# A change to a kernel

A Trainium2 kernel in Tile for eight cores. Each change is traced through the code before it is run; then its result is given, and at the end why.

## The inputs

From the reference program:

~~~python
D_MODEL = 1024
BATCH = 1
SEQ = 256
DEPTH = 2
D_FF = 2816
D_MIX = D_MODEL
POOL_CH = D_MIX // 2
POOL_WINDOWS = (2, 4, 8, 16)
POOL_GROUPS = len(POOL_WINDOWS)
POOL_GC = POOL_CH // POOL_GROUPS
CONV_CH = D_MIX - POOL_CH
CONV_WIDTH = 31
AB_IN = POOL_CH + 2 * CONV_CH
SGU_CH = D_MIX
SGU_HEADS = 8
SGU_HC = SGU_CH // SGU_HEADS
CHUNK = 128
N_EVEN = (DEPTH + 1) // 2
N_ODD = DEPTH // 2
EPS = 1e-6
kernel_name = "hybrid_pool_conv_sgu_macaron"
_drawn_inputs = setup_float32
def setup_float32(seed: int = 0) -> dict:
    key = jax.random.key(0)
    ks = iter(jax.random.split(key, 32))
    def nrm(shape, scale):
        return jax.random.normal(next(ks), shape, jnp.float32) * scale
    def gain(shape):
        return 1.0 + nrm(shape, 0.05)
    return {
        "x": nrm((BATCH, SEQ, D_MODEL), 1.0),
        "ffn1_norm": gain((DEPTH, D_MODEL)),
        "ffn1_w_in": nrm((DEPTH, D_MODEL, 2 * D_FF), D_MODEL ** -0.5),
        "ffn1_w_out": nrm((DEPTH, D_FF, D_MODEL), D_FF ** -0.5),
        "mix_norm": gain((DEPTH, D_MODEL)),
        "ffn2_norm": gain((DEPTH, D_MODEL)),
        "ffn2_w_in": nrm((DEPTH, D_MODEL, 2 * D_FF), D_MODEL ** -0.5),
        "ffn2_w_out": nrm((DEPTH, D_FF, D_MODEL), D_FF ** -0.5),
        "ab_w_in": nrm((N_EVEN, D_MODEL, AB_IN), D_MODEL ** -0.5),
        "pool_w": nrm((N_EVEN, POOL_GROUPS, POOL_GC, POOL_GC), POOL_GC ** -0.5),
        "pool_b": nrm((N_EVEN, POOL_GROUPS, POOL_GC), 0.02),
        "pool_scale": 0.5 + nrm((N_EVEN, POOL_CH), 0.05),
        "conv_w": nrm((N_EVEN, CONV_WIDTH, CONV_CH), CONV_WIDTH ** -0.5),
        "conv_b": nrm((N_EVEN, CONV_CH), 0.02),
        "conv_ln_g": gain((N_EVEN, CONV_CH)),
        "conv_ln_b": nrm((N_EVEN, CONV_CH), 0.02),
        "ab_w_out": nrm((N_EVEN, D_MIX, D_MODEL), D_MIX ** -0.5),
        "sgu_w_in": nrm((N_ODD, D_MODEL, 2 * SGU_CH), D_MODEL ** -0.5),
        "sgu_ln_g": gain((N_ODD, SGU_CH)),
        "sgu_ln_b": nrm((N_ODD, SGU_CH), 0.02),
        "sgu_w": nrm((N_ODD, SGU_HEADS, CHUNK, CHUNK), CHUNK ** -0.5),
        "sgu_b": 1.0 + nrm((N_ODD, SGU_HEADS, CHUNK), 0.05),
        "sgu_w_out": nrm((N_ODD, SGU_CH, D_MODEL), SGU_CH ** -0.5),
        "final_norm": gain((D_MODEL,)),
    }
def setup_float32(seed=0):
    import zlib
    import numpy as np
    out = dict(_drawn_inputs(seed))
    spreads = {}
    factors = {'pool_b': 7.805,
     'conv_b': 3.172,
     'conv_ln_b': 6.462,
     'sgu_ln_g': 3.727,
     'sgu_ln_b': 8.0,
     'sgu_b': 3.485}
    for name, (base, spread) in spreads.items():
        noise = np.random.default_rng([zlib.crc32(name.encode()), seed]).standard_normal(out[name].shape)
        drawn = base * np.exp(spread * noise) if base else spread * noise
        out[name] = __import__('jax').numpy.asarray(drawn.astype(out[name].dtype))
    for name, factor in factors.items():
        out[name] = (out[name] * factor).astype(out[name].dtype)
    return out
def setup_inputs():
    return {k: jnp.asarray(v).astype(jnp.bfloat16) for k, v in setup_float32(0).items()}
~~~

## The kernel

This version passes the check below. Parts that the changes do not touch are left out, as marked.

~~~python
import ml_dtypes
import numpy as np
import concourse.bass as bass
from concourse import mybir
EIGHT = ("core_a", "core_b", "hbm")
BF = mybir.dt.bfloat16
F32 = mybir.dt.float32
AF = mybir.ActivationFunctionType
OP = mybir.AluOpType
D, FF, FS = 1024, 2816, 352
MT = [128, 128, 96]
EPS = 1e-6
WINDOWS = (2, 4, 8, 16)
def input_shard_spec():
    return {
        "ffn1_w_out": (None, EIGHT, None),
        "ffn2_w_out": (None, EIGHT, None),
        "sgu_w": (None, EIGHT, None, None),
        "sgu_w_out": (None, EIGHT, None),
        "sgu_ln_g": (None, EIGHT),
        "sgu_ln_b": (None, EIGHT),
        "sgu_b": (None, EIGHT, None),
# ... lines 23 to 43 left out
def kernel(tc, ins, outs):
    nc = tc.nc
    E = mybir.EngineType
# ... lines 47 to 49 left out
    sel_np = np.tile(np.eye(16, dtype=np.float32), (8, 1))
    st2_np = np.tile(np.eye(64, dtype=np.float32), (2, 1)) * 0.5
# ... lines 52 to 55 left out
    with tc.sbuf_pool(name="sb", bufs=1) as P, tc.sbuf_pool(name="wk", bufs=2) as W, \
            tc.psum_pool(name="ps", bufs=1) as PP:
        def psum(tag, shape, dt=F32):
            return PP.tile(shape, dt, tag=tag, name="ps_" + tag, bufs={"g": 3, "u": 2}.get(tag, 1))
        recv_a2a, recv_ag, recv_st, recv_rt = {}, {}, {}, {}
        shared = []
        for h in range(2):
            for l in range(6):
                for n in range(2):
                    recv_a2a[h, l, n] = P.tile([128, 512], BF, name=f"ra{h}{l}{n}")
                    recv_ag[h, l, n] = P.tile([128, 128, 4], BF, name=f"rg{h}{l}{n}")
                    shared += [recv_a2a[h, l, n][:], recv_ag[h, l, n][:]]
                recv_rt[h, l] = P.tile([128, 1], F32, name=f"rt{h}{l}")
                shared.append(recv_rt[h, l][:])
            for m in range(2):
                recv_st[h, m] = P.tile([128, 8, 6], F32, name=f"rs{h}{m}")
                shared.append(recv_st[h, m][:])
        n_cc = 2 * (6 * 5 + 2)
        xt = [P.tile([128, D], BF, name=f"xt{h}") for h in range(2)]
        xown = P.tile([32, D], BF, name="xown")
        consts = P.tile([128, 224], BF, name="consts")
        ident = consts[:, 0:128]
        sel = {1.0: consts[:, 128:144], 0.5: consts[:, 144:160]}
        st2 = consts[:, 160:224]
        prmA = P.tile([16, 128], BF, name="prmA")
        prm0 = P.tile([40, 128], BF, name="prm0")
        prm1 = P.tile([32, 128], BF, name="prm1")
        band = P.tile([128, 3, 128], BF, name="band")
        win, wout = {}, {}
        for l in (0, 2, 3, 5):
            win[l] = P.tile([128, 8, 2, FS], BF, name=f"win{l}")
            wout[l] = P.tile([128, 3, D], BF, name=f"wout{l}")
        wab = P.tile([128, 8, 192], BF, name="wab")
        wabo_p = P.tile([128, D], BF, name="wabo_p")
        wabo_c = P.tile([64, D], BF, name="wabo_c")
        poolw = P.tile([64, 128], BF, name="poolw")
        wsg = P.tile([128, 8, 2, 128], BF, name="wsg")
        wsgo = P.tile([128, D], BF, name="wsgo")
        sgw = P.tile([128, 128], BF, name="sgw")
        sgb_row = P.tile([1, 128], BF, name="sgb_row")
        sgbb = P.tile([128, 128], BF, name="sgbb")
        convb_row = P.tile([1, 64], BF, name="convb_row")
        ones_col = P.tile([128, 1], BF, name="ones_col")
        ones_row = P.tile([1, 128], BF, name="ones_row")
        warm = P.tile([128, 512], BF, name="warm")
        mhalf = P.tile([128, 1], F32, name="mhalf")
        gvA = P.tile([128, 16], F32, name="gvA")
        gvec = P.tile([128, 40], F32, name="gvec")
        gv1 = P.tile([128, 32], F32, name="gv1")
        pbh = P.tile([128, 1], F32, name="pbh")
        gbuf = P.tile([128, 288], BF, name="gbuf")
        cdiag = P.tile([128, 16, 64], BF, name="cdiag")
        wT = P.tile([128, 128], BF, name="wT")
        tsg = P.tile([128, 128], F32, name="tsg")
        junk = P.tile([128, 1], F32, name="junk")
        SP = nc.sync
        ACT = nc.scalar
        def ffn_src(l):
            i, nm = {0: (0, "ffn1"), 2: (0, "ffn2"), 3: (1, "ffn1"), 5: (1, "ffn2")}[l]
            return ins[nm + "_w_in"][i], ins[nm + "_w_out"][i]
        def dma(o, i):
            return SP.dma_start(out=o, in_=i)
        def load_win(l, k):
            src = ffn_src(l)[0][k * 128:(k + 1) * 128, :].rearrange("p (g f) -> p g f", g=2)
            return dma(win[l][:, k, :, :], src[:, :, bass.ds(pid * FS, FS)])
        def load_wout(l, j):
            m = MT[j]
            return dma(wout[l][:m, j, :], ffn_src(l)[1][j * 128:j * 128 + m, :])
        def load_wab(lo, sec):
            src = ins["ab_w_in"][0].rearrange("(k p) f -> p k f", p=128)
            return dma(wab[:, :, lo:lo + 64], src[:, :, bass.ds(pid * 64 + sec, 64)])
# ... lines 127 to 142 left out
        def timed(l):
            dur = [.52] * 8 + [.76, .76, .57]
            if l == 4:
                dur = [.36] * 8 + [.76, .18, .05, .18]
            return list(zip(dur, loads_for(l)))
# ... lines 148 to 153 left out
        last_mm = []
        def pe_mm(*a, **k):
            last_mm.append(nc.tensor.matmul(*a, **k))
            return last_mm[-1]
        def pe_tr(*a, **k):
            last_mm.append(nc.tensor.transpose(*a, **k))
            return last_mm[-1]
        def op(eng):
            return lambda d, o, *deps: (eng, d, o, deps)
        PE, DVE, AC, PO, DMA = (op(e) for e in ("PE", "DVE", "ACT", "PO", "DMA"))
        def G(l):
            if l in (0, 3):
                o = {0: 0, 3: 8}[l]
                return gvA[:, o:o + 8]
            o = {1: 0, 2: 16, 4: 8, 5: 24, 6: 32}[l]
            return gvec[:, o:o + 8]
        with tc.manual_schedule(engines={E.PE, E.DVE, E.Activation, E.Pool, E.SP}), \
                tc.collective(replica_groups=groups, shared_outs=shared, sems=n_cc) as cc:
            sem_i = [0]
            def next_sem():
                sem_i[0] += 1
                return cc.sems[sem_i[0] - 1]
            def a2a(dst, src):
                s = next_sem()
                inc = cc.remote_dma_broadcast_einops(
                    dst[:], src[:], remote_sem=s, rearrange="R (S p) f -> S (R p) f")
                cc.wait_inc(s, inc, acquire=[dst[:]])
            def allgather(dst, src, pat):
                s = next_sem()
                inc = cc.remote_dma_broadcast_einops(dst[:], src[:], remote_sem=s, repeat=pat)
                cc.wait_inc(s, inc, acquire=[dst[:]])
            def rsqrt(src, m, tagn):
                r = W.tile([m, 1], F32, name="rs" + tagn, tag="rs" + tagn, bufs=4)
                nc.gpsimd.tensor_tensor(r[:], src, mhalf[:m, :], OP.pow)
                return r
            xn, xres, rtok = {}, {}, {}
            def xk(h, l, k):
                return xn[h, l, k // 4][:, :, k % 4]
            pid = SP.partition_id()
            ACT.dma_start(out=xt[0][:], in_=ins["x"][0, 0:128, :])
            ACT.dma_start(out=prmA[:], in_=ins["ffn1_norm"][:, :].rearrange("l (k p) -> (l k) p", p=128))
            ACT.dma_start(out=consts[:], in_=const_d[:, :])
            nc.vector.memset(warm[:], 0.0)
            nc.vector.memset(mhalf[:], -0.5)
            nc.vector.memset(ones_col[:], 1.0 / 1024.0)
            nc.vector.memset(ones_row[:], 1.0)
# ... lines 200 to 212 left out
            small = [
# ... lines 214 to 223 left out
                (convb_row[:], ins["conv_b"][:, :])]
            for o_, i_ in small[3:] + small[:3]:
                nc.gpsimd.dma_start(out=o_, in_=i_)
            for lo, sec in ((0, 512), (64, 1024), (128, 0)):
                load_wab(lo, sec)
            fill = [0]
            def dummies(dst):
                n, fill[0] = fill[0], 0
                while n > 0:
                    w = min(dst.shape[-1], 128)
                    pe_mm(dst[:, :w], warm[:, 0:128], warm[:, :w], start=True, stop=True)
                    n -= w
            def prm_setupA():
                pt = psum("u", [128, 16], BF)
                pe_tr(pt[:], prmA[:, :], ident[0:16, 0:16])
                nc.vector.tensor_copy(gvA[:], pt[:])
            def prm_setup0():
                pt = psum("u", [128, 40], BF)
                pe_tr(pt[:], prm0[:, :], ident[0:40, 0:40])
                nc.vector.tensor_copy(gvec[:], pt[:])
# ... lines 244 to 251 left out
            def start(h):
                ss = W.tile([128, 1], F32, name="ss")
                sq = W.tile([128, D], BF, name="sqs", bufs=1)
                ACT.activation(sq[:], xt[h][:], AF.Square, accum_out=ss[:])
                pts = []
                for n, tag in ((0, "sel"), (1, "u")):
                    xn[h, 0, n] = P.tile([128, 128, 4], BF, name=f"xn0{h}{n}")
                    pt = psum(tag, [128, 4, 128], BF)
                    pts.append(pt)
                    for b in range(4):
                        pe_tr(pt[:, b, :], xt[h][:, (4 * n + b) * 128:(4 * n + b + 1) * 128], ident)
                nc.vector.tensor_tensor(
                    xn[h, 0, 0][:].rearrange("p t k -> p k t"), pts[0][:],
                    G(0)[:, 0:4].unsqueeze(2).to_broadcast([128, 4, 128]), OP.mult)
                nc.vector.tensor_tensor(
                    xn[h, 0, 1][:].rearrange("p t k -> p k t"), pts[1][:],
                    G(0)[:, 4:8].unsqueeze(2).to_broadcast([128, 4, 128]), OP.mult)
                ms = W.tile([128, 1], F32, name="ms1")
                nc.vector.tensor_scalar(ms[:], ss[:], 1.0 / D, EPS, OP.mult, OP.add)
                rtok[h, 0] = rsqrt(ms[:], 128, "1")
            def start_own():
# ... lines 273 to 275 left out
                for h in range(2):
                    xres[h] = P.tile([128, 8, 16], F32, name=f"xr{h}i")
                    nc.vector.tensor_copy(xres[h][:], pt[:, :, h * 16:(h + 1) * 16])
            def out_steps(h, l, parts):
                po = {}
                def mm(j, last):
                    lhs, rhs = parts(j)
                    for n in range(2):
                        if j == 0:
                            po[n] = psum(f"o{n}", [128, 512])
                            dummies(po[n][:, 0:128])
                        pe_mm(po[n][:], lhs, rhs[:, n * 512:(n + 1) * 512],
                                              start=j == 0, stop=last)
                        if last:
                            sb = W.tile([128, 512], BF, name=f"part{h}{n}")
                            if n == 0:
                                ACT.copy(sb[:], po[n][:])
                            else:
                                nc.vector.tensor_copy(sb[:], po[n][:])
                            a2a(recv_a2a[h, l, n], sb)
                return mm
            def back(h, l):
                st = {}
                sl = sel[1.0 if l in (1, 4) else 0.5]
                def p1(n):
                    if n == 0:
                        st["xnew"] = P.tile([128, 8, 16], F32, name=f"xr{h}{l}")
                        st["sq"] = W.tile([128, 8, 16], BF, name="sq")
                    xnew = st["xnew"]
                    ks = slice(4 * n, 4 * n + 4)
                    pss = psum("sel", [128, 4, 16])
                    dummies(pss[:].rearrange("p a b -> p (a b)"))
                    for b in range(4):
                        pe_mm(pss[:, b, :], recv_a2a[h, l, n][:, b * 128:(b + 1) * 128],
                                         sl, start=True, stop=True)
                    nc.vector.tensor_tensor(xnew[:, ks, :], xres[h][:, ks, :], pss[:], OP.add)
                    xs = P.tile([128, 16, 4], BF, name=f"xsend{h}{l}{n}")
                    nc.vector.tensor_tensor(xs[:].rearrange("p t k -> p k t"), xnew[:, ks, :],
                                            G(l + 1)[:, ks].unsqueeze(2).to_broadcast([128, 4, 16]), OP.mult)
                    allgather(recv_ag[h, l, n], xs, "R p t k -> S p (R t) k")
                    xn[h, l + 1, n] = recv_ag[h, l, n]
                    if n == 1:
                        xres[h] = xnew
                        ACT.activation(st["sq"][:], xnew[:], AF.Square)
                def p2():
                    pst = psum("u", [16, 1])
                    for b in range(8):
                        pe_mm(pst[:], st["sq"][:, b, :], ones_col[:], start=b == 0, stop=b == 7)
                    ms = W.tile([16, 1], F32, name="ms")
                    nc.vector.tensor_scalar(ms[:], pst[:], EPS, None, OP.add)
                    r = rsqrt(ms[:], 16, "16")
                    allgather(recv_rt[h, l], r, "R p o -> S (R p) o")
                    rtok[h, l + 1] = recv_rt[h, l]
                return [("P1a", lambda: p1(0), [PE(.09, "S0", "A0"), DVE(.42, "xs0", "S0"), DMA(.36, "X0", "xs0")]),
                        ("P1b", lambda: p1(1), [PE(.09, "S1", "A1"), DVE(.42, "xs1", "S1"), DMA(.36, "X1", "xs1"),
                                                AC(.2, "sq", "xs1")]),
                        ("P2", p2, [PE(.21, "pst", "sq"), DVE(.07, "ms", "pst"), PO(.51, "pw", "ms"),
                                    DMA(.01, "R", "pw")])]
            def ffn_front(h, l):
                ht = W.tile([128, 3, 128], BF, name=f"ht{h}")
                st = {}
                def proj(c, pt=None):
                    m = MT[c]
                    if pt is None:
                        pt = psum("g", [128, 2, m])
                        dummies(pt[:].rearrange("p g m -> p (g m)"))
                        for k in range(8):
                            pe_mm(pt[:], xk(h, l, k), win[l][:, k, :, c * 128:c * 128 + m],
                                                  start=k == 0, stop=k == 7)
                    s = W.tile([128, 128], BF, name="silu", bufs=4)
                    ACT.activation(s[:, :m], pt[:, 0, :], AF.Silu, scale=rtok[h, l][:])
                    st[c] = (pt, s)
                def tr(c):
                    m = MT[c]
                    pt, s = st[c]
                    hh = W.tile([128, 128], BF, name="hh", bufs=3)
                    nc.vector.scalar_tensor_tensor(hh[:, :m], pt[:, 1, :], rtok[h, l][:], s[:, :m], OP.mult, OP.mult)
                    st["hh", c] = hh
                def tr2(c):
                    m = MT[c]
                    pT = psum("u", [m, 128], BF)
                    pe_tr(pT[:], st["hh", c][:, :m], ident)
                    if c == 1:
                        ACT.copy(ht[:m, c, :], pT[:])
                    else:
                        nc.vector.tensor_copy(ht[:m, c, :], pT[:])
                o = out_steps(h, l, lambda j: (ht[:MT[j], j, :], wout[l][:MT[j], j, :]))
                def first():
                    pts = [psum(t, [128, 2, MT[c]]) for c, t in enumerate("ggg")]
                    for k in range(8):
                        if k == 6:
                            prm_setup1()
                        for c in range(3):
                            pe_mm(pts[c][:], xk(h, l, k), win[l][:, k, :, c * 128:c * 128 + MT[c]],
                                             start=k == 0, stop=k == 7)
                    for c in range(3):
                        proj(c, pts[c])
                fr = []
                for c, d in enumerate((1.05, 1.05, .79)):
                    fr.append((f"C{c}", lambda c=c: proj(c),
                               [PE(d / 2, "ca", "X0"), PE(d / 2, f"c{c}", "X1"), AC(.25, f"s{c}", f"c{c}", "R")]))
                tt = []
                for c in range(3):
                    cp = (AC if c == 1 else DVE)(.15, f"ht{c}", f"tp{c}")
                    tt.append([(f"T{c}", lambda c=c: tr(c), [DVE(.26, f"hh{c}", f"s{c}")]),
                               (f"U{c}", lambda c=c: tr2(c), [PE(.07, f"tp{c}", f"hh{c}"), cp])])
                oo = [("O0", lambda: o(0, False), [PE(.53, "o0", "ht0")]),
                      ("O1", lambda: o(1, False), [PE(.53, "o1", "ht1")]),
                      ("Oy", lambda: o(2, True), [PE(.53, "oy", "ht2"), AC(.48, "p0", "oy"), DVE(.6, "p1", "oy"),
                                                  DMA(.36, "A0", "p0"), DMA(.36, "A1", "p1")])]
                if (h, l) == (0, 0):
                    cf = ("CF", first, [PE(3.5, "c2"), AC(.3, "s0", "c2"), AC(.25, "s1"), AC(.22, "s2")])
                    return [cf, tt[0][0], tt[1][0], tt[0][1], tt[2][0], tt[1][1], tt[2][1]] + oo
                return [fr[0], fr[1], tt[0][0], tt[0][1], fr[2], tt[1][0], tt[1][1], oo[0], tt[2][0], tt[2][1],
                        oo[1], oo[2]]
            utok = {}
            def ab_front(h):
# ... lines 393 to 396 left out
                def proj():
                    pt = psum("g", [128, 192])
                    dummies(pt[:])
                    for k in range(8):
                        pe_mm(pt[:], xk(h, l, k), wab[:, k, :], start=k == 0, stop=k == 7)
                    st["pt"] = pt
                def gate():
                    pt = st["pt"]
                    r = rtok[h, l]
                    rh = W.tile([128, 1], F32, name="rh")
                    nc.vector.tensor_scalar(rh[:], r[:], 0.5, None, OP.mult)
                    th = W.tile([128, 64], F32, name="th")
                    ACT.activation(th[:], pt[:, 64:128], AF.Tanh, scale=rh[:])
                    ar = W.tile([128, 64], F32, name="ar")
                    nc.vector.tensor_scalar(ar[:], pt[:, 0:64], r[:], None, OP.mult)
                    utok[h] = P.tile([128, 64], BF, name=f"utok{h}")
                    ACT.activation(utok[h][:], pt[:, 128:192], AF.Copy, scale=r[:])
                    gt = W.tile([128, 2, 64], BF, name="gt")
                    nc.vector.scalar_tensor_tensor(
                        gt[:], th[:].unsqueeze(1).to_broadcast([128, 2, 64]), 1.0,
                        ar[:].unsqueeze(1).to_broadcast([128, 2, 64]), OP.add, OP.mult)
                    st["gt"] = gt
# ... lines 419 to 423 left out
                def pool():
# ... lines 425 to 430 left out
                    pl = W.tile([64, 128], BF, name="pl")
                    ACT.copy(pl[:], pp[:])
                    st["pl"] = pl
                def conv():
# ... lines 435 to 440 left out
                    bst = P.tile([128, 6], F32, name=f"bst{h}0")
                    nc.vector.bn_stats(bst[:], py[:])
                    allgather(recv_st[h, 0], bst, "R p s -> S p R s")
                    ysb = W.tile([128, 64], F32, name="ysb")
                    ACT.copy(ysb[:], py[:])
                    st["y"] = ysb
                def mix():
                    pm = psum("u", [128, 128])
                    pe_mm(pm[:], poolw[:], st["pl"][:], start=True, stop=True)
                    mp = W.tile([128, 128], BF, name="mp")
                    nc.vector.tensor_scalar(mp[:], pm[:], pbh[:], gv1[:, 1:2], OP.add, OP.mult)
                    st["mp"] = mp
                def ln():
                    mv = W.tile([128, 2], F32, name="mv")
                    nc.vector.bn_aggr(mv[:], recv_st[h, 0][:].rearrange("p r s -> p (r s)"))
                    ve = W.tile([128, 1], F32, name="ve")
                    nc.vector.tensor_scalar(ve[:], mv[:, 1:2], EPS, None, OP.add)
                    r = rsqrt(ve[:], 128, "v")
                    st["ln"] = (mv, r)
                def ln2():
                    mv, r = st["ln"]
                    yn = W.tile([128, 64], BF, name="yn")
                    nc.vector.tensor_scalar(yn[:], st["y"][:], mv[:, 0:1], r[:], OP.subtract, OP.mult)
                    st["yn"] = yn
                def ln3():
                    pt = psum("u", [64, 128], BF)
                    pe_tr(pt[:], st["yn"][:], ident)
                    mc = W.tile([64, 128], BF, name="mc")
                    ACT.activation(mc[:], pt[:], AF.Silu, bias=gv1[0:64, 3:4], scale=gv1[0:64, 2:3])
                    st["mc"] = mc
                o = out_steps(h, l, lambda j: (st["mc"][:], wabo_c[:]) if j else (st["mp"][:], wabo_p[:]))
                return [("C0", proj, [PE(.4, "ca", "X0"), PE(.4, "c0", "X1")]),
                        ("gate", gate, [DVE(.07, "rh", "R"), AC(.2, "th", "c0", "rh"), DVE(.19, "ar", "c0"),
                                        AC(.2, "ut", "c0"), DVE(.2, "gt", "th", "ar")]),
                        ("T", tr, [PE(.07, "tp", "gt"), DVE(.13, "g0", "tp"), AC(.16, "g1", "tp")]),
                        ("conv", conv, [PE(.6, "cv", "g0", "g1"), DVE(.13, "bs", "cv"), DMA(.07, "B", "bs"),
                                        AC(.1, "y", "cv")]),
                        ("pool", pool, [PE(.1, "pp", "ut"), AC(.16, "pl", "pp")]),
                        ("mix", mix, [PE(.07, "pm", "pl"), DVE(.32, "mp", "pm")]),
                        ("ln", ln, [DVE(.12, "mv", "B"), DVE(.07, "ve", "mv"), PO(.51, "rv", "ve")]),
                        ("O0", lambda: o(0, False), [PE(.53, "o0", "mp")]),
                        ("ln2", ln2, [DVE(.22, "yn", "rv")]),
                        ("ln3", ln3, [PE(.07, "yt", "yn"), AC(.34, "mc", "yt")]),
                        ("Oy", lambda: o(1, True), [PE(.53, "oy", "mc"), AC(.48, "p0", "oy"), DVE(.6, "p1", "oy"),
                                                    DMA(.36, "A0", "p0"), DMA(.36, "A1", "p1")])]
            def sgu_setup():
                msk = W.tile([128, 128], BF, name="msk")
                nc.gpsimd.affine_select(msk[:], sgw[:], [[-1, 128]], OP.is_ge, 0.0, base=0, channel_multiplier=1)
                pt = psum("u", [128, 128], BF)
                pe_tr(pt[:], msk[:], ident)
                nc.vector.tensor_copy(wT[:], pt[:])
                p2_ = psum("u", [128, 128])
                pe_mm(p2_[:], sgbb[:], wT[:], start=True, stop=False)
                pe_mm(p2_[:], ones_row[:], sgb_row[:], start=False, stop=True)
                nc.vector.tensor_copy(tsg[:], p2_[:])
            def sgu_front(h):
# ... lines 497 to 504 left out
                def gel():
                    pt = st["pt"]
                    v = W.tile([128, 128], F32, name="v")
                    ACT.activation(v[:], pt[:, 1, :], AF.Gelu, scale=rtok[h, l][:])
                    bst = P.tile([128, 6], F32, name=f"bst{h}1")
                    nc.vector.bn_stats(bst[:], v[:])
                    allgather(recv_st[h, 1], bst, "R p s -> S p R s")
                    u = W.tile([128, 128], BF, name="usg")
# ... lines 513 to 516 left out
                def tu():
                    pT = psum("u", [128, 128], BF)
                    pe_tr(pT[:], st["u"][:], ident)
                    uT = W.tile([128, 128], BF, name="uT")
                    nc.vector.tensor_copy(uT[:], pT[:])
                    st["uT"] = uT
                def ln():
                    mv = W.tile([128, 2], F32, name="mv")
                    nc.vector.bn_aggr(mv[:], recv_st[h, 1][:].rearrange("p r s -> p (r s)"))
                    ve = W.tile([128, 1], F32, name="ve")
                    nc.vector.tensor_scalar(ve[:], mv[:, 1:2], EPS, None, OP.add)
                    st["ln"] = (mv, rsqrt(ve[:], 128, "v"))
                def mixm():
                    mv, r = st["ln"]
                    vn = W.tile([128, 128], BF, name="vn")
                    nc.vector.tensor_scalar(vn[:], st["v"][:], mv[:, 0:1], r[:], OP.subtract, OP.mult)
                    st["vn"] = vn
                def mixn():
                    pm = psum("g", [128, 128])
                    dummies(pm[:])
                    pe_mm(pm[:], st["vn"][:], wT[:], start=True, stop=True)
                    z = W.tile([128, 128], F32, name="z")
                    nc.vector.scalar_tensor_tensor(z[:], pm[:], gv1[:, 4:5], tsg[:], OP.mult, OP.add)
                    zu = W.tile([128, 128], BF, name="zu")
                    nc.vector.tensor_tensor(zu[:], z[:], st["uT"][:], OP.mult)
                    st["zu"] = zu
                o = out_steps(h, l, lambda j: (st["zu"][:], wsgo[:]))
                return [("C0", proj, [PE(.53, "ca", "X0"), PE(.53, "c0", "X1")]),
                        ("gel", gel, [AC(.25, "v", "c0", "R"), DVE(.2, "bs", "v"), DMA(.07, "B", "bs"),
                                      AC(.25 + 1.4 * h, "u", "c0")]),
                        ("tu", tu, [PE(.07, "ut", "u"), DVE(.13, "uT", "ut")]),
                        ("ln", ln, [DVE(.12, "mv", "B"), DVE(.07, "ve", "mv"), PO(.51, "rv", "ve")]),
                        ("vn", mixm, [DVE(.26, "vn", "rv")]),
                        ("mixm", mixn, [PE(.07, "pm", "vn"), DVE(.26, "z", "pm"),
                                        DVE(.2, "zu", "z", "uT")]),
                        ("Oy", lambda: o(0, True), [PE(.53, "oy", "zu"), AC(.48, "p0", "oy"), DVE(.6, "p1", "oy"),
                                                    DMA(.36, "A0", "p0"), DMA(.36, "A1", "p1")])]
            def final(h):
                r = {}
                osb = P.tile([128, D], BF, name=f"osb{h}")
                def one(n):
                    pt = psum(f"o{n}", [128, 4, 128], BF)
                    for b in range(4):
                        pe_tr(pt[:, b, :], xk(h, 6, 4 * n + b), ident)
                    flat = pt[:].rearrange("p a b -> p (a b)")
                    cs = slice(512 * n, 512 * n + 512)
                    if n == 0:
                        nc.vector.tensor_scalar(osb[:, cs], flat, rtok[h, 6][:], None, OP.mult)
                    else:
                        ACT.activation(osb[:, cs], flat, AF.Copy, scale=rtok[h, 6][:])
                    dma(out[0, h * 128:(h + 1) * 128, cs], osb[:, cs])
                return [("F0", lambda: one(0), [PE(.27, "f0", "X0"), DVE(.4, "q0", "f0", "R")]),
                        ("F1", lambda: one(1), [PE(.27, "f1", "X1"), AC(.57, "q1", "f1", "R")])]
            def stream(h):
                s = []
                for l in range(6):
                    if l == 1:
                        f = ab_front(h)
                    elif l == 4:
                        f = sgu_front(h)
                    else:
                        f = ffn_front(h, l)
                    b = back(h, l)
                    if (h, l) == (1, 0):
                        f = [("st1", lambda: start(1), [PE(.55, "st"), DVE(1.3, "xn", "st"), PE(.01, "X0", "xn"),
                                                        AC(1.04, "sq1"), PO(.51, "R", "xn")])] + f
                    if (h, l) == (0, 0):
                        b = [("prm0", prm_setup0, [PE(.05, "pq"), DVE(.1, "pz", "pq")])] + b
                        b = [("own", start_own, [PE(.3, "own")])] + b
                    if (h, l) == (0, 3):
                        f = f[:-1] + [("sg", sgu_setup, [PE(.07, "g1"), DVE(.13, "g2", "g1"), PE(.2, "g3", "g2"),
                                                         DVE(.2, "g4", "g3")])] + f[-1:]
                    if (h, l) == (1, 3):
                        f.append(("tab", lambda: ACT.activation(junk[:], mhalf[:], AF.Gelu), [AC(1.4, "tab")]))
                    s += [(name, l, fn, ops) for name, fn, ops in f + b]
                s += [(name, 6, fn, ops) for name, fn, ops in final(h)]
                return s
            LAT = {("PE", "DVE"): .2, ("PE", "ACT"): .2, ("ACT", "DVE"): .12, ("ACT", "PE"): .12, ("DVE", "PE"): .16,
                   ("DVE", "ACT"): .12, ("DVE", "DVE"): .13, ("DVE", "PO"): .16, ("PO", "DVE"): .1,
                   ("DVE", "DMA"): .13, ("ACT", "DMA"): .13, ("PO", "DMA"): .1, ("DMA", "PE"): .72, ("DMA", "DVE"): .72,
                   ("DMA", "ACT"): .72}
            def simulate(ops, clock, done, floor):
                clock, done = dict(clock), dict(done)
                pe, dmas, first = None, [], None
                for eng, d, o, deps in ops:
# ... lines 602 to 605 left out
                    for x in deps:
                        if x in done:
                            te, et = done[x]
                            t = max(t, te + LAT.get((et, eng), 0.0))
                    if eng == "DMA":
                        clock["PO"] = t + .1
                        t = max(t + .35, clock["DMA"])
                        dmas.append((t, t + d))
                    if first_pe or (pe is None and not any(x[0] == "PE" for x in ops)):
                        pe = t
                    first = t if first is None else min(first, t)
                    clock[eng] = t + d
                    done[o] = (t + d, eng)
                return first, pe, clock, done, dmas
            def plan(streams, forced):
                clock = dict(PE=0.0, DVE=0.0, ACT=0.0, PO=0.0, DMA=0.0)
                pos = [0] * len(streams)
                done = [dict() for _ in streams]
                owner, galloc, steps, exch = None, [], [], []
                while any(pos[h] < len(q) for h, q in enumerate(streams)):
                    cand = []
                    for h, q in enumerate(streams):
                        if pos[h] == len(q) or (forced and forced[0] != h):
                            continue
                        name, l, fn, ops = q[pos[h]]
                        if name[0] in "OF" and owner not in (None, h):
                            continue
                        floor = 0.0
                        ng = {"CF": 3, "C0": 1, "C1": 1, "C2": 1, "conv": 1, "mixm": 1}.get(name, 0)
                        if ng and len(galloc) >= 3:
                            old = galloc[len(galloc) + ng - 4]
                            if old[0] is None:
                                continue
                            floor = old[0] + .2
                        fs, pe, c, dn, dm = simulate(ops, clock, done[h], floor)
                        bias = .3 if name[0] == "P" else 0.0
                        cand.append((fs - bias, l, h, pe, c, dn, dm, ng))
                    _, l, h, pe, c, dn, dm, ng = min(cand, key=lambda x: x[:3])
                    if forced:
                        forced = forced[1:]
                    name, l, fn, ops = streams[h][pos[h]]
                    gap = pe - clock["PE"]
                    dum = 0
                    if gap > .3 and l < 6 and name in ("C0", "C1", "C2", "P1a", "P1b", "O0", "Oy", "conv", "mixm"):
                        dum = int((gap - .2) * 1300)
                    pos[h] += 1
                    clock, done[h] = c, dn
                    exch += dm
                    if name[0] == "O":
                        owner = None if name == "Oy" else h
                    if ng:
                        for i in range(ng):
                            rel = {1: "gate", 4: "gel"}.get(l, f"T{i}" if ng == 3 else "T" + name[1])
                            galloc.append([None if name[0] == "C" else max(c["ACT"], c["DVE"]), h, rel])
                    for gi in galloc:
                        if gi[0] is None and gi[1:] == [h, name]:
                            gi[0] = max(c["ACT"], c["DVE"])
                    steps.append((fn, dum, c["PE"], name, h, l))
                return steps, exch
            def place(steps, exch, loads, t0):
                exch = sorted(exch)
                at = {}
                t = t0
                loads = list(loads)
                ei = 0
                while loads:
                    d = loads[0][0]
                    while ei < len(exch) and exch[ei][1] <= t:
                        ei += 1
                    if ei < len(exch) and exch[ei][0] < t + d + .1:
                        t = exch[ei][1] + .05
                        continue
                    anchor = 0
                    for i, x in enumerate(steps):
                        if x[2] <= t - 1.2 and x[3] != "ln":
                            anchor = i
                    at.setdefault(anchor, []).append(loads.pop(0)[1])
                    t += max(d + .05, .5)
                return at
            def emit(steps, at):
                for i, (fn, dum, *_) in enumerate(steps):
                    fill[0] = dum
                    fn()
                    fill[0] = 0
                    if i in at:
                        mm = last_mm[-1]
                        for ld in at[i]:
                            d = ld()
                            tc.add_manual_dep(
                                d.ins, mm.ins.name,
                                mybir.DependencyInfo(mybir.DependencyClass.Sync, mybir.DependencyReason.DATA),
                                reason="pace")
            pw = psum("o0", [128, 512])
            for _ in range(6):
                pe_mm(pw[:], warm[:, 0:128], warm[:], start=True, stop=True)
            prm_setupA()
            start(0)
            steps, exch = plan([stream(0), stream(1)], [0, 0, 0, 0, 0, 0, 0, 1, 0, 0, 0, 0])
            emit(steps, place(steps, exch, queue, 8.0))
~~~

## The check

Each version is built for the chip and then run in the instruction-level simulator with its race detector on. The run must end, and the outputs must be finite and agree with the reference within bounds. A version can fail by a data race, a semaphore race, a deadlock, NaN or inf, wrong values, a read of memory that it has not written, or a refusal by the build. The simulator fills memory that was never written with NaN and refuses most reads of bytes that still belong to an earlier tile. Tile gives a tile its slot at its first write; tiles of one tag take their slots in the order in which the code first writes them, while other ready work may be reordered; a deadlock over slots is found when the kernel is built. The race detector takes semaphore waits and drains, with what follows from them, as order. Queue order serves between TensorE's matmuls and transposes, except in the row-tile case below; on another engine it does not order a compute instruction's write after an earlier compute instruction's read, whatever the distance. It also counts as data races, when nothing orders them, two engines on one PSUM bank and 32-partition quadrant, reads included; two matmuls from different row tiles of one tiling mode into one bank and quadrant; and two Pool instructions in which different Q7 cores both read or both write the same 16 partitions, the cores being counted from each operand's start partition. A wait on an engine's compute instruction covers its earlier compute instructions. Most reads of SBUF or PSUM bytes last written under another tensor's name are refused, padding included.

## Change 1, to the kernel above

~~~diff
--- before.py
+++ after.py
@@ -61,16 +61,18 @@
         shared = []
         for h in range(2):
             for l in range(6):
+                for n, w_ in enumerate((512, 256, 256)):
+                    recv_a2a[h, l, n] = P.tile([128, w_], BF, name=f"ra{h}{l}{n}")
+                    shared.append(recv_a2a[h, l, n][:])
                 for n in range(2):
-                    recv_a2a[h, l, n] = P.tile([128, 512], BF, name=f"ra{h}{l}{n}")
                     recv_ag[h, l, n] = P.tile([128, 128, 4], BF, name=f"rg{h}{l}{n}")
-                    shared += [recv_a2a[h, l, n][:], recv_ag[h, l, n][:]]
+                    shared.append(recv_ag[h, l, n][:])
                 recv_rt[h, l] = P.tile([128, 1], F32, name=f"rt{h}{l}")
                 shared.append(recv_rt[h, l][:])
             for m in range(2):
                 recv_st[h, m] = P.tile([128, 8, 6], F32, name=f"rs{h}{m}")
                 shared.append(recv_st[h, m][:])
-        n_cc = 2 * (6 * 5 + 2)
+        n_cc = 2 * (6 * 6 + 2)
         xt = [P.tile([128, D], BF, name=f"xt{h}") for h in range(2)]
         xown = P.tile([32, D], BF, name="xown")
         consts = P.tile([128, 224], BF, name="consts")
@@ -99,6 +101,7 @@
         ones_row = P.tile([1, 128], BF, name="ones_row")
         warm = P.tile([128, 512], BF, name="warm")
         mhalf = P.tile([128, 1], F32, name="mhalf")
+        eyef = P.tile([128, 128], F32, name="eyef")
         gvA = P.tile([128, 16], F32, name="gvA")
         gvec = P.tile([128, 40], F32, name="gvec")
         gv1 = P.tile([128, 32], F32, name="gv1")
@@ -186,6 +189,10 @@
                 r = W.tile([m, 1], F32, name="rs" + tagn, tag="rs" + tagn, bufs=4)
                 nc.gpsimd.tensor_tensor(r[:], src, mhalf[:m, :], OP.pow)
                 return r
+            def rsqrt_eps(src, tagn):
+                r = W.tile([128, 1], F32, name="rs" + tagn, tag="rs" + tagn, bufs=4)
+                nc.gpsimd.tensor_scalar(r[:], src, EPS, -0.5, OP.add, OP.pow)
+                return r
             xn, xres, rtok = {}, {}, {}
             def xk(h, l, k):
                 return xn[h, l, k // 4][:, :, k % 4]
@@ -229,8 +236,8 @@
             fill = [0]
             def dummies(dst):
                 n, fill[0] = fill[0], 0
+                w = min(dst.shape[-1], 128)
                 while n > 0:
-                    w = min(dst.shape[-1], 128)
                     pe_mm(dst[:, :w], warm[:, 0:128], warm[:, :w], start=True, stop=True)
                     n -= w
             def prm_setupA():
@@ -287,36 +294,46 @@
                         pe_mm(po[n][:], lhs, rhs[:, n * 512:(n + 1) * 512],
                                               start=j == 0, stop=last)
                         if last:
-                            sb = W.tile([128, 512], BF, name=f"part{h}{n}")
                             if n == 0:
+                                sb = W.tile([128, 512], BF, name=f"part{h}0")
                                 ACT.copy(sb[:], po[n][:])
-                            else:
-                                nc.vector.tensor_copy(sb[:], po[n][:])
-                            a2a(recv_a2a[h, l, n], sb)
+                                a2a(recv_a2a[h, l, 0], sb)
+                                continue
+                            sb = W.tile([128, 256], BF, name=f"part{h}1")
+                            nc.vector.tensor_copy(sb[:], po[n][:, 0:256])
+                            a2a(recv_a2a[h, l, 1], sb)
+                            sb = W.tile([128, 256], BF, name=f"part{h}2")
+                            ACT.copy(sb[:], po[n][:, 256:512])
+                            a2a(recv_a2a[h, l, 2], sb)
                 return mm
             def back(h, l):
                 st = {}
                 sl = sel[1.0 if l in (1, 4) else 0.5]
                 def p1(n):
                     if n == 0:
-                        st["xnew"] = P.tile([128, 8, 16], F32, name=f"xr{h}{l}")
+                        st["xnew"] = P.tile([128, 8, 16], F32, name=f"xr{h}{l}") if l < 5 else None
                         st["sq"] = W.tile([128, 8, 16], BF, name="sq")
                     xnew = st["xnew"]
                     ks = slice(4 * n, 4 * n + 4)
-                    pss = psum("sel", [128, 4, 16])
+                    pss = psum("u" if n else "sel", [128, 4, 16])
                     dummies(pss[:].rearrange("p a b -> p (a b)"))
+                    pe_mm(pss[:].rearrange("p a b -> p (a b)"), eyef[:],
+                          xres[h][:, ks, :].rearrange("p a b -> p (a b)"), start=True, stop=False)
                     for b in range(4):
-                        pe_mm(pss[:, b, :], recv_a2a[h, l, n][:, b * 128:(b + 1) * 128],
-                                         sl, start=True, stop=True)
-                    nc.vector.tensor_tensor(xnew[:, ks, :], xres[h][:, ks, :], pss[:], OP.add)
+                        src = recv_a2a[h, l, 0] if n == 0 else recv_a2a[h, l, 1 + b // 2]
+                        c = b if n == 0 else b % 2
+                        pe_mm(pss[:, b, :], src[:, c * 128:(c + 1) * 128], sl, start=False, stop=b == 3)
                     xs = P.tile([128, 16, 4], BF, name=f"xsend{h}{l}{n}")
-                    nc.vector.tensor_tensor(xs[:].rearrange("p t k -> p k t"), xnew[:, ks, :],
+                    nc.vector.tensor_tensor(xs[:].rearrange("p t k -> p k t"), pss[:],
                                             G(l + 1)[:, ks].unsqueeze(2).to_broadcast([128, 4, 16]), OP.mult)
                     allgather(recv_ag[h, l, n], xs, "R p t k -> S p (R t) k")
                     xn[h, l + 1, n] = recv_ag[h, l, n]
+                    ACT.activation(st["sq"][:, ks, :], pss[:], AF.Square)
+                    if xnew is not None:
+                        ACT.copy(xnew[:, ks, :], pss[:])
                     if n == 1:
+                        st["old"] = xres[h]
                         xres[h] = xnew
-                        ACT.activation(st["sq"][:], xnew[:], AF.Square)
                 def p2():
                     pst = psum("u", [16, 1])
                     for b in range(8):
@@ -326,9 +343,11 @@
                     r = rsqrt(ms[:], 16, "16")
                     allgather(recv_rt[h, l], r, "R p o -> S (R p) o")
                     rtok[h, l + 1] = recv_rt[h, l]
-                return [("P1a", lambda: p1(0), [PE(.09, "S0", "A0"), DVE(.42, "xs0", "S0"), DMA(.36, "X0", "xs0")]),
-                        ("P1b", lambda: p1(1), [PE(.09, "S1", "A1"), DVE(.42, "xs1", "S1"), DMA(.36, "X1", "xs1"),
-                                                AC(.2, "sq", "xs1")]),
+                return [("P1a", lambda: p1(0), [PE(.13, "rs"), PE(.09, "S0", "A0"), DVE(.14, "xs0", "S0"),
+                                                DMA(.36, "X0", "xs0"), AC(.12, "sqa", "S0"), AC(.12, "xwa")]),
+                        ("P1b", lambda: p1(1), [PE(.13, "rs"), PE(.05, "Sx", "A1"), PE(.05, "S1", "A2"),
+                                                DVE(.14, "xs1", "S1"), DMA(.36, "X1", "xs1"), AC(.12, "sq", "S1"),
+                                                AC(.12, "xw")]),
                         ("P2", p2, [PE(.21, "pst", "sq"), DVE(.07, "ms", "pst"), PO(.51, "pw", "ms"),
                                     DMA(.01, "R", "pw")])]
             def ffn_front(h, l):
@@ -381,8 +400,8 @@
                                (f"U{c}", lambda c=c: tr2(c), [PE(.07, f"tp{c}", f"hh{c}"), cp])])
                 oo = [("O0", lambda: o(0, False), [PE(.53, "o0", "ht0")]),
                       ("O1", lambda: o(1, False), [PE(.53, "o1", "ht1")]),
-                      ("Oy", lambda: o(2, True), [PE(.53, "oy", "ht2"), AC(.48, "p0", "oy"), DVE(.6, "p1", "oy"),
-                                                  DMA(.36, "A0", "p0"), DMA(.36, "A1", "p1")])]
+                      ("Oy", lambda: o(2, True), [PE(.26, "oz", "ht2"), PE(.26, "oy"), AC(.48, "p0", "oz"), DVE(.33, "p1", "oy"),
+                                                  AC(.27, "p2", "oy"), DMA(.36, "A0", "p0"), DMA(.18, "A1", "p1"), DMA(.18, "A2", "p2")])]
                 if (h, l) == (0, 0):
                     cf = ("CF", first, [PE(3.5, "c2"), AC(.3, "s0", "c2"), AC(.25, "s1"), AC(.22, "s2")])
                     return [cf, tt[0][0], tt[1][0], tt[0][1], tt[2][0], tt[1][1], tt[2][1]] + oo
@@ -403,10 +422,8 @@
                 def gate():
                     pt = st["pt"]
                     r = rtok[h, l]
-                    rh = W.tile([128, 1], F32, name="rh")
-                    nc.vector.tensor_scalar(rh[:], r[:], 0.5, None, OP.mult)
                     th = W.tile([128, 64], F32, name="th")
-                    ACT.activation(th[:], pt[:, 64:128], AF.Tanh, scale=rh[:])
+                    ACT.activation(th[:], pt[:, 64:128], AF.Tanh, scale=r[:])
                     ar = W.tile([128, 64], F32, name="ar")
                     nc.vector.tensor_scalar(ar[:], pt[:, 0:64], r[:], None, OP.mult)
                     utok[h] = P.tile([128, 64], BF, name=f"utok{h}")
@@ -453,10 +470,7 @@
                 def ln():
                     mv = W.tile([128, 2], F32, name="mv")
                     nc.vector.bn_aggr(mv[:], recv_st[h, 0][:].rearrange("p r s -> p (r s)"))
-                    ve = W.tile([128, 1], F32, name="ve")
-                    nc.vector.tensor_scalar(ve[:], mv[:, 1:2], EPS, None, OP.add)
-                    r = rsqrt(ve[:], 128, "v")
-                    st["ln"] = (mv, r)
+                    st["ln"] = (mv, rsqrt_eps(mv[:, 1:2], "v"))
                 def ln2():
                     mv, r = st["ln"]
                     yn = W.tile([128, 64], BF, name="yn")
@@ -470,19 +484,19 @@
                     st["mc"] = mc
                 o = out_steps(h, l, lambda j: (st["mc"][:], wabo_c[:]) if j else (st["mp"][:], wabo_p[:]))
                 return [("C0", proj, [PE(.4, "ca", "X0"), PE(.4, "c0", "X1")]),
-                        ("gate", gate, [DVE(.07, "rh", "R"), AC(.2, "th", "c0", "rh"), DVE(.19, "ar", "c0"),
+                        ("gate", gate, [AC(.2, "th", "c0", "R"), DVE(.19, "ar", "c0", "R"),
                                         AC(.2, "ut", "c0"), DVE(.2, "gt", "th", "ar")]),
                         ("T", tr, [PE(.07, "tp", "gt"), DVE(.13, "g0", "tp"), AC(.16, "g1", "tp")]),
                         ("conv", conv, [PE(.6, "cv", "g0", "g1"), DVE(.13, "bs", "cv"), DMA(.07, "B", "bs"),
                                         AC(.1, "y", "cv")]),
                         ("pool", pool, [PE(.1, "pp", "ut"), AC(.16, "pl", "pp")]),
                         ("mix", mix, [PE(.07, "pm", "pl"), DVE(.32, "mp", "pm")]),
-                        ("ln", ln, [DVE(.12, "mv", "B"), DVE(.07, "ve", "mv"), PO(.51, "rv", "ve")]),
+                        ("ln", ln, [DVE(.12, "mv", "B"), PO(.55, "rv", "mv")]),
                         ("O0", lambda: o(0, False), [PE(.53, "o0", "mp")]),
                         ("ln2", ln2, [DVE(.22, "yn", "rv")]),
                         ("ln3", ln3, [PE(.07, "yt", "yn"), AC(.34, "mc", "yt")]),
-                        ("Oy", lambda: o(1, True), [PE(.53, "oy", "mc"), AC(.48, "p0", "oy"), DVE(.6, "p1", "oy"),
-                                                    DMA(.36, "A0", "p0"), DMA(.36, "A1", "p1")])]
+                        ("Oy", lambda: o(1, True), [PE(.26, "oz", "mc"), PE(.26, "oy"), AC(.48, "p0", "oz"), DVE(.33, "p1", "oy"),
+                                                    AC(.27, "p2", "oy"), DMA(.36, "A0", "p0"), DMA(.18, "A1", "p1"), DMA(.18, "A2", "p2")])]
             def sgu_setup():
                 msk = W.tile([128, 128], BF, name="msk")
                 nc.gpsimd.affine_select(msk[:], sgw[:], [[-1, 128]], OP.is_ge, 0.0, base=0, channel_multiplier=1)
@@ -523,9 +537,7 @@
                 def ln():
                     mv = W.tile([128, 2], F32, name="mv")
                     nc.vector.bn_aggr(mv[:], recv_st[h, 1][:].rearrange("p r s -> p (r s)"))
-                    ve = W.tile([128, 1], F32, name="ve")
-                    nc.vector.tensor_scalar(ve[:], mv[:, 1:2], EPS, None, OP.add)
-                    st["ln"] = (mv, rsqrt(ve[:], 128, "v"))
+                    st["ln"] = (mv, rsqrt_eps(mv[:, 1:2], "v"))
                 def mixm():
                     mv, r = st["ln"]
                     vn = W.tile([128, 128], BF, name="vn")
@@ -545,12 +557,12 @@
                         ("gel", gel, [AC(.25, "v", "c0", "R"), DVE(.2, "bs", "v"), DMA(.07, "B", "bs"),
                                       AC(.25 + 1.4 * h, "u", "c0")]),
                         ("tu", tu, [PE(.07, "ut", "u"), DVE(.13, "uT", "ut")]),
-                        ("ln", ln, [DVE(.12, "mv", "B"), DVE(.07, "ve", "mv"), PO(.51, "rv", "ve")]),
+                        ("ln", ln, [DVE(.12, "mv", "B"), PO(.55, "rv", "mv")]),
                         ("vn", mixm, [DVE(.26, "vn", "rv")]),
                         ("mixm", mixn, [PE(.07, "pm", "vn"), DVE(.26, "z", "pm"),
                                         DVE(.2, "zu", "z", "uT")]),
-                        ("Oy", lambda: o(0, True), [PE(.53, "oy", "zu"), AC(.48, "p0", "oy"), DVE(.6, "p1", "oy"),
-                                                    DMA(.36, "A0", "p0"), DMA(.36, "A1", "p1")])]
+                        ("Oy", lambda: o(0, True), [PE(.26, "oz", "zu"), PE(.26, "oy"), AC(.48, "p0", "oz"), DVE(.33, "p1", "oy"),
+                                                    AC(.27, "p2", "oy"), DMA(.36, "A0", "p0"), DMA(.18, "A1", "p1"), DMA(.18, "A2", "p2")])]
             def final(h):
                 r = {}
                 osb = P.tile([128, D], BF, name=f"osb{h}")
@@ -582,12 +594,14 @@
                                                         AC(1.04, "sq1"), PO(.51, "R", "xn")])] + f
                     if (h, l) == (0, 0):
                         b = [("prm0", prm_setup0, [PE(.05, "pq"), DVE(.1, "pz", "pq")])] + b
-                        b = [("own", start_own, [PE(.3, "own")])] + b
+                        b = [("own", start_own, [PE(.3, "own")]), ("half", lambda: nc.gpsimd.tensor_scalar(
+                            wab[:, :, 64:128], wab[:, :, 64:128], 0.5, None, OP.mult), [PO(1.0, "half")])] + b
                     if (h, l) == (0, 3):
                         f = f[:-1] + [("sg", sgu_setup, [PE(.07, "g1"), DVE(.13, "g2", "g1"), PE(.2, "g3", "g2"),
                                                          DVE(.2, "g4", "g3")])] + f[-1:]
                     if (h, l) == (1, 3):
-                        f.append(("tab", lambda: ACT.activation(junk[:], mhalf[:], AF.Gelu), [AC(1.4, "tab")]))
+                        i_ = [x[0] for x in f].index("C2") + 1
+                        f.insert(i_, ("tab", lambda: ACT.activation(junk[:], mhalf[:], AF.Gelu), [AC(1.4, "tab")]))
                     s += [(name, l, fn, ops) for name, fn, ops in f + b]
                 s += [(name, 6, fn, ops) for name, fn, ops in final(h)]
                 return s
@@ -613,7 +627,8 @@
                         dmas.append((t, t + d))
                     if first_pe or (pe is None and not any(x[0] == "PE" for x in ops)):
                         pe = t
-                    first = t if first is None else min(first, t)
+                    if o != "rs":
+                        first = t if first is None else min(first, t)
                     clock[eng] = t + d
                     done[o] = (t + d, eng)
                 return first, pe, clock, done, dmas
@@ -646,8 +661,8 @@
                     name, l, fn, ops = streams[h][pos[h]]
                     gap = pe - clock["PE"]
                     dum = 0
-                    if gap > .3 and l < 6 and name in ("C0", "C1", "C2", "P1a", "P1b", "O0", "Oy", "conv", "mixm"):
-                        dum = int((gap - .2) * 1300)
+                    if gap > .25 and l < 6 and name in ("C0", "C1", "C2", "P1a", "P1b", "O0", "Oy", "conv", "mixm"):
+                        dum = int((gap - .15) * 1600)
                     pos[h] += 1
                     clock, done[h] = c, dn
                     exch += dm
@@ -700,5 +715,6 @@
                 pe_mm(pw[:], warm[:, 0:128], warm[:], start=True, stop=True)
             prm_setupA()
             start(0)
+            nc.vector.tensor_copy(eyef[:], ident)
             steps, exch = plan([stream(0), stream(1)], [0, 0, 0, 0, 0, 0, 0, 1, 0, 0, 0, 0])
             emit(steps, place(steps, exch, queue, 8.0))
~~~

### Trace

1. Inventory, in diff order.
- `recv_a2a[h, l, n]`: widths 512, 512 become 512, 256, 256; `n_cc` 64 becomes 76.
- New tile `eyef` [128,128] F32; new helper `rsqrt_eps`, a Pool `tensor_scalar` on tag `rsv`.
- `dummies`: `w` moved out of the loop.
- `out_steps`: bank `o1` is evacuated in two halves, DVE and ACT, with tiles `part{h}1` and `part{h}2` of [128,256] and three a2a calls.
- `p1`: the residual is added by an fp32 matmul in PSUM; the n=1 tile moves from tag `sel` to `u`; DVE and ACT both read `pss`; `xnew` is None at l=5; `sq` is written in halves.
- `gate`: `rh` removed, with the 0.5 moved into `wab[:, :, 64:128]` by a Pool step `half`; both `ln` lose `ve`.
- `tab` moves after `C2`; planner costs, `first` and the dummy formula change; `eyef` is filled after `start(0)`.

2. Semaphores. `next_sem` indexes `cc.sems[sem_i[0] - 1]`. One (h, l) calls a2a three times, allgather twice in `p1` and once in `p2`: 6. Six layers give 36, and each h adds `recv_st[h, 0]` and `recv_st[h, 1]`: 38. Two halves give 76, which is `2 * (6 * 6 + 2)`. The last index is 75. Each semaphore has one send and one wait, so no other increment can meet a wait. The core has 256.

3. a2a shapes. For n=1, `sb` is [128,256] and `recv_a2a[h, l, 1]` is [128,256]; n=2 likewise. The pattern "R (S p) f -> S (R p) f" splits only partitions, so 256 columns pass through. In `p1(1)`, b=0,1 read tile 1 at c=0,1 and b=2,3 read tile 2 at c=0,1. These are `po[1]` columns 0:128, 128:256, 256:384 and 384:512, the old order.

4. Does the split evacuation of `o1` collide? DVE reads `po[n][:, 0:256]` and ACT reads `po[n][:, 256:512]`, the same bank and quadrants. The Trainium skill's PSUM page counts two readers on one bank and quadrant as a collision even at disjoint columns. The tile framework, however, serializes any same-bank pair of two engines within one tensor, and both accesses are to one tile. The same covers `pss`: DVE for `xs`, then ACT for `AF.Square` and `ACT.copy`. No semaphore is hand-written there, and nothing is inside a critical section.

5. Accumulation in `pss`. Any dummies write columns 0:64 with start=True. Then `eyef` times `xres[h][:, ks, :]` writes 64 columns with start=True, stop=False. Then four bf16 matmuls write columns 0:16, 16:32, 32:48 and 48:64 with start=False. By the PSUM page, the first clears the bank's bits and sets them on its 64 columns over all four quadrants, so each later matmul adds. No second start=True falls between them: the tile owns its bank and its PE instructions are consecutive in the closure.
   Is the single stop a problem, since only b=3 has it? On the chip last_mm acts as 0x0 and has no effect, and b=3 is the last matmul of the group, so the sum in columns 0:48 is complete. Value: identity.T @ xres is xres, K=128, M=128, N=64, both operands F32, output F32 in PSUM; then `recv @ sl` is added, as the old DVE add did.

6. Who writes `eyef`? `nc.vector.tensor_copy(eyef[:], ident)` stands before `plan` and `emit`, so before every `p1`. It converts bf16 to F32; zeros and ones are exact. `ident` comes from the `consts` DMA. Written and read under one name.

7. `xres` first trip. `start_own` creates `xres[0]` and `xres[1]`. The forced list is seven steps of stream 0 (CF to U2), `st1` of stream 1, then four of stream 0: O0, O1, Oy, own. So `own` precedes any P1a of either stream. Middle trip, l=2: both halves read the old `xres[h]`, because it is replaced only at the end of n=1; `xnew` halves 0:4 and 4:8 are both written by `ACT.copy`. Last trip, l=5: `xnew` is None, no copy is made, `xres[h]` becomes None afterwards, and nothing reads it: `final` uses `xk` and `rtok`.

8. `sq`. All eight blocks are written, 0:4 in P1a and 4:8 in P1b, before `p2` reads b=0..7. The tag has two slots and each stream holds at most one from P1a to P2. Can a third be wanted while two are live? Only if one stream reached its next P1a before its own P2, and its list order forbids that. The slot allocator takes from a free pool.

9. PSUM tags. `g` 3, `u` 2, `sel`, `o0`, `o1` are 8 banks, unchanged. Could `u` deadlock with P1b on it? The `pss` tile is written, then read by DVE and ACT within the same closure, and its matmuls wait on a2a data sent in the earlier Oy closure. Its release depends on no later step, and every printed `u` tile is likewise used up within its step. The tag `sel` loses one user. The loop ends with nothing held.

10. `half`. `load_wab` for sections 512, 1024 and 0 is issued before `start`, so the DMA into columns 64:128 precedes the Pool multiply in code order and is waited for. Could a `wab` read be issued before it? Stream 0 reaches l=1 only after its l=0 list. Stream 1 needs C0 to P2 at l=0 first, while `half` is the step right after the forced `own`, with the early Pool clock as its start. So it is picked at once or nearly so, well before. A late pick would scale one stream wrongly; the order does not give that. Scaling bf16 by 0.5 is exact, and tanh(r·x/2) is unchanged. The columns match `pt[:, 64:128]`. In-place elementwise on Pool, SBUF only, start partition 0 for both operands, so core ownership agrees.

11. Removed DVE blocks. `rh` took the wait on `recv_rt`; now ACT reads `r[:]` itself, as its Copy activation for `utok` already does, and its dependency is traced. With `ve` gone, Pool reads `mv[:, 1:2]` in SBUF directly: (var + EPS)^-0.5. Its tile is [128,1] F32 on `rsv`, 4 slots as before. The Skill does not say which ALU ops Pool's scalar form takes; the kernel's Pool already runs `OP.pow` in its two-tensor form.

12. Space. `eyef` adds 512 bytes per partition, the two l=5 `xr` tiles free 1024, and the receive and part totals stay equal. No growth.

13. Planner. `A2` is supplied by all three Oy variants; "C2" exists in the (1,3) list, so `.index` succeeds. `tab` uses only `mhalf` and `junk`. Could `cand` become empty? That needs stream 1 to take two `g` tiles between stream 0's C0 and C1. After C0, C1 can start at the PE clock; a tie goes to the lower layer, so stream 1 would have to enter its own C0 one layer behind at that moment, while its half-layer lag puts it later in its list. Parts of `simulate` are left out, so exact times cannot be formed. Could `place` put a weight load after its reader? Exchange time per layer is the same in sum, and steps are slightly earlier; `loads_for` and `queue` are left out, so this stays a small residual risk.

14. `dummies`: `dst.shape[-1]` is constant in the loop, so hoisting changes nothing. Larger counts still write start=True before the real group's start=True.

15. Weighing. No certain fault was found. The riskiest new access is the ACT and DVE pair on `pss` and on the halves of `o1`, closed by same-bank serialization within a tile; next is the fp32-then-bf16 group, closed by start=True on all 64 columns. The remainder is schedule shift in `plan` and `place`. The forecast is a pass.

Verdict before the run: it passes the check (chance of passing: 85 in 100).

### Result

The version was refused by the build.

~~~text
AssertionError: tensor_scalar on nc.gpsimd: op0=add and op1=pow must each be one of bypass, add, subtract, mult, max, min, is_equal, is_gt, is_ge, is_le, is_lt, the Pool engine's TENSOR_SCALAR op set (neuron-cc: NCC_IXCG966 "Instruction engine check failed (Pool)"; a bit-vector op pair is a Vector-engine-only form there, NCC_IBIR766). not_equal and the bit-vector ops run on nc.vector.tensor_scalar; divide, pow, mod and abs_max on neither engine's tensor_scalar
~~~

## Trying a fix

The assertion names `op0=add` and `op1=pow` of a `tensor_scalar` on `nc.gpsimd`, and lists the Pool op set: `add` is in it, `pow` is on neither engine's `tensor_scalar`. The only such pair printed is in `rsqrt_eps`, a helper added by change 1 and called by both `ln` closures. Step 11 left open which ALU ops Pool's scalar form takes; the kernel's earlier `OP.pow` goes through `tensor_tensor` against `mhalf`, another form. To keep this part of the change, a repair has to give (variance + EPS)^-0.5 on Pool with no DVE step. The sum fits `tensor_scalar` with `OP.add` alone, and `rsqrt` already supplies the power. Mending the helper cures both callers. The Pool `tensor_scalar` of step `half` uses only `OP.mult`, which the list allows; no other printed `tensor_scalar` takes `pow`.

~~~diff
--- before.py
+++ after.py
@@ -191,7 +191,7 @@
                 return r
             def rsqrt_eps(src, tagn):
-                r = W.tile([128, 1], F32, name="rs" + tagn, tag="rs" + tagn, bufs=4)
-                nc.gpsimd.tensor_scalar(r[:], src, EPS, -0.5, OP.add, OP.pow)
-                return r
+                ve = W.tile([128, 1], F32, name="ve")
+                nc.gpsimd.tensor_scalar(ve[:], src, EPS, None, OP.add)
+                return rsqrt(ve[:], 128, tagn)
             xn, xres, rtok = {}, {}, {}
             def xk(h, l, k):
~~~

Pool's scalar form now gets only `add`, and `pow` runs in the form that the passing kernel uses. The tile `ve` restores a 4-byte tile on two slots, each freed by the power, so space and slots are safe. Both Pool instructions start at partition 0, and Tile orders the second after the first. The build stopped early, so a second fault may show in the fp32 group on `pss` or the shifted schedule; that is the main risk. Chance of passing: 80 in 100.

The patched version passed the check.

The run confirms that the build accepts `add` alone in Pool's `tensor_scalar` and that the whole patched version passes the check; it was not run on a chip. The patch cures the fault. It gives up the single fused Pool instruction, while the planner still books one `PO(.55, "rv", "mv")`. The sum could also return to DVE in both `ln` closures, at the cost of that part of the change.

## Why change 1 failed

The rule that decides the case comes from the build's message: each op of a `tensor_scalar` is checked against the list of that instruction on its engine, and what the engine runs in another instruction does not count. Moving the line to `nc.vector` would not have helped either. Before the change the two `ln` closures kept clear of the rule: the add was a DVE `tensor_scalar` into `ve`, and the power took its exponent from the tensor `mhalf`.

On a chip. The build refuses this version, so no program exists and nothing reaches a chip.

The trace in hindsight. Step 11 went wrong. It looked at the Pool instruction and closed on "the kernel's Pool already runs `OP.pow` in its two-tensor form", which lent the legality of one instruction to another without evidence. The code before the change was a hint: each printed rsqrt used two instructions on two engines and took the exponent as a tensor, although an immediate -0.5 would have been shorter. The hint does not prove the rule, which the message states.

Step 15 then left this new instruction out of its list of risks, naming `pss`, `o1` and the planner instead. The patched version passed with all three as the change made them.

The count of 38 semaphores per stream in step 2 holds. Step 13 names too few ways for `cand` to become empty: by the printed `plan`, stream 1 taking two `g` tiles between stream 0's C1 and C2 also empties it, and so do the same orders with the streams exchanged. The patched version was built, so its plan met none of them. Step 5 drops a transpose where it writes `recv @ sl`: with the received slice as the stationary operand, the product added is `src.T @ sl`, as in the old code, so its conclusion stands.

To carry over. When a change fuses two instructions into one `tensor_scalar`, check each op against that instruction's own list on its engine; that Pool runs `pow` in `tensor_tensor` does not show that its `tensor_scalar` takes it.
